# A change to a kernel

A Trainium2 kernel in raw Bass. Each change is traced through the code before it is run; then its result is given, and at the end why.

## The inputs

From the reference program:

~~~python
D_MODEL = 1024
BATCH = 1
SEQ = 1024
DEPTH = 1
CHUNK = 64
Q_BLOCK = 128
EPS = 1e-6
MIX_WIDTH = D_MODEL
SB_HEAD_DIM = 64
SB_HEADS = (MIX_WIDTH // 2) // SB_HEAD_DIM
SB_WIDTH = SB_HEADS * SB_HEAD_DIM
MLA_V = 64
MLA_HEADS = (MIX_WIDTH - SB_WIDTH) // MLA_V
MLA_WIDTH = MLA_HEADS * MLA_V
MLA_NOPE = 64
MLA_ROPE = 32
MLA_Q_RANK = 384
MLA_KV_RANK = 256
ROPE_THETA = 10000.0
IN_SPLITS = (SB_WIDTH, SB_WIDTH, SB_WIDTH, MLA_Q_RANK, MLA_KV_RANK, MLA_ROPE)
IN_WIDTH = sum(IN_SPLITS)
MEM_TOKENS = 256
MEM_HEADS = 4
MEM_HEAD_DIM = D_MODEL // MEM_HEADS
N_GROUPS = 4
EXPERTS_PER_GROUP = 4
N_EXPERTS = N_GROUPS * EXPERTS_PER_GROUP
EXPERT_TOP_K = 2
EXPERT_FF = 512
kernel_name = "hybrid_stickbreak_mla_mem_hmoe_layer"
~~~

The reference program's inputs, by name, type and shape:

~~~text
x: float32 [1, 1024, 1024]
mem: float32 [1, 256, 1024]
positions: int32 [1, 1024]
norm_mix_g: float32 [1024]
w_in: float32 [1024, 2208]
mla_q_norm_g: float32 [384]
w_uq: float32 [384, 768]
mla_kv_norm_g: float32 [256]
w_ukv: float32 [256, 1024]
mla_qn_g: float32 [64]
mla_qr_g: float32 [32]
mla_kn_g: float32 [64]
mla_kr_g: float32 [32]
sb_out_g: float32 [512]
mla_out_g: float32 [512]
w_o: float32 [1024, 1024]
norm_mem_g: float32 [1024]
mem_src_g: float32 [1024]
w_mq: float32 [1024, 1024]
w_mkv: float32 [1024, 2048]
mem_qhead_g: float32 [256]
mem_khead_g: float32 [256]
w_mo: float32 [1024, 1024]
norm_moe_g: float32 [1024]
w_group: float32 [1024, 4]
b_group: float32 [4]
w_router: float32 [1024, 16]
b_router: float32 [16]
w_gate: float32 [16, 1024, 512]
w_up: float32 [16, 1024, 512]
w_down: float32 [16, 512, 1024]
~~~

## The kernel

This version passes the check below. Parts that the changes do not touch are left out, as marked.

~~~python
import math
import numpy as np
import concourse.bass as bass
from concourse import mybir
from contextlib import ExitStack
F32 = mybir.dt.float32
F32R = mybir.dt.float32r
BF16 = mybir.dt.bfloat16
I32 = mybir.dt.int32
ACT = mybir.ActivationFunctionType
ALU = mybir.AluOpType
AX = mybir.AxisListType
P = 128
SEQ, DM, MEM = 1024, 1024, 256
# ... lines 15 to 29 left out
FC = FF // P
# ... lines 31 to 35 left out
STRIPS = P // TAIL
ROOM = P + TAIL
PIECE = DM // STRIPS
SLOTS = (2 * SEQ) // ROOM + NE + 2
TAB = SLOTS + 2
PARTS = 4
# ... lines 42 to 88 left out
    def add(kind, key, engine, n=2):
        for half in range(n):
# ... lines 91 to 140 left out
def moe_layer(nc, x, mem, positions, norm_mix_g, w_in, mla_q_norm_g, w_uq, mla_kv_norm_g, w_ukv,
# ... lines 142 to 149 left out
    for _, engine in ROUNDS:
# ... lines 151 to 158 left out
    with ctx:
# ... lines 160 to 169 left out
        psum = ctx.enter_context(nc.psum_tensor("psum", [P, 8, 512], F32))
# ... lines 171 to 274 left out
        xT = (over("rows_high", F32R, 46080, DC, P), over("rows_rest", F32R, 47104, DC, P))
        hrow = cut(48128, FF)
        hTe = (over("hidden_high", F32R, 48992, FC, P), over("hidden_rest", F32R, 49504, FC, P))
# ... lines 278 to 296 left out
        ident = small("ident", [P, P])
        before = small("before", [P, P])
# ... lines 299 to 369 left out
        share_t = cut(9376, TAB)
# ... lines 371 to 373 left out
        ysb_t = cut(9600, PIECE)
        h_t = cut(9856, P)
        hT_t = cut(9984, P)
        xg_t = cut(12864, PIECE)
# ... lines 378 to 483 left out
        s_st = [sem(f"{m}_loaded") for m in ("gate", "up", "down")]
# ... lines 485 to 487 left out
        s_go = sem("gather_allowed")
# ... lines 489 to 491 left out
        s_xh = sem("slot_rows_high_ready")
        s_xl = sem("slot_rows_rest_ready")
        s_gf = sem("gate_product")
        s_ua = sem("up_product")
        s_xgt = sem("tail_rows_gathered")
        s_si = sem("silu_ready")
        s_h = sem("expert_hidden_ready")
        s_ht = sem("expert_hidden_transposed")
        s_hth = sem("expert_hidden_high_ready")
        s_htl = sem("expert_hidden_rest_ready")
        s_y = sem("down_product")
        s_yo = sem("down_copied")
        s_ys = sem("sums_begun")
        s_ya = sem("expert_rows_added")
        s_yf = sem("expert_rows_free")
# ... lines 507 to 512 left out
        def bank(i):
            return psum[:, i, :]
# ... lines 515 to 532 left out
        def _(sp):
# ... lines 534 to 541 left out
            def load(e, part, cond=None):
                src = (w_gate, w_up, w_down)[part][bass.ds(e, 1), :, :].rearrange("e (k p) n -> p (e k) n", p=P)
                sp.dma_start(stage[part][:, :, :], src, cond=cond).then_inc(s_st[part], 16)
# ... lines 545 to 608 left out
            for k in range(2):
                for half in range(2):
                    sp.dma_start(w_kv[k][half], w_ukv[rows(k), 512 * half:512 * half + 512]).then_inc(s_wuq, 16)
            sp.wait_ge(s_o, N_UNITS)
            sp.dma_start(wo_raw[:, :, :], chunks(w_o, 0, DM)).then_inc(s_wo, 16)
            for h in range(HEADS):
                sp.wait_ge(s_ms, ROWS * (PAIRS + h // 2 + 1))
                sp.dma_start(wmq_raw[:, h, :], w_mq[rows(h), :]).then_inc(s_wmq[h], 16)
            def load_x(j):
                sp.dma_start(x_in[:, j % 2, :], x2[rows(ORDER[j]), :]).then_inc(s_x[j % 2], 16)
            sp.wait_ge(s_mo, N_UNITS)
            load_x(0)
            load_x(1)
            sp.wait_ge(s_spill, 16)
            sp.dma_start(mkT1.rearrange("p a b -> p (a b)"), mkT_dram).then_inc(s_mk1, 16)
            for j in range(2, T):
                sp.wait_ge(s_h1, 2 * (j - 2) + 1)
                load_x(j)
            sp.wait_ge(s_msq, T)
            sp.dma_start(moe_g, norm_moe_g.partition_broadcast(P)).then_inc(s_moeg, 16)
            sp.wait_ge(s_om, 2 * T)
            for i in range(4):
                sp.dma_start(mvo_raw[:, 2 * i:2 * i + 2, :],
                             mvo_dram[:, 2 * DM * i:2 * DM * (i + 1)].rearrange("p (a b) -> p a b", a=2)).then_inc(s_mvo[i], 16)
            for j in range(T):
                if j == T - 2:
                    sp.wait_ge(s_mq, T)
                    load(0, 0)
                    load(0, 1)
                sp.wait_ge(s_tn, j + 1)
                sp.dma_start(tn_dram[rows(ORDER[j]), :], tn).then_inc(s_tnd, 16)
                sp.dma_start(out2[rows(ORDER[j]), :].rearrange("p (a b) -> p a b", a=DC),
                             h2[:, :, rows(ORDER[j])]).then_inc(s_ys, 16)
            sp.wait_ge(s_mop, T)
            load(0, 2)
            sp.wait_ge(s_plan, 1)
            n_slots = sp.value_load(ends_i[0:1, NE - 1:NE], min_val=NE, max_val=SLOTS - 1)
            def next_weights(part, rests_done, tail_made, e, new):
                if part == 1:
                    sp.wait_ge(s_ua, tail_made)
                sp.wait_ge(s_lo[part], rests_done)
                if part != 1:
                    sp.wait_ge((s_gf, s_ua, s_y)[part], tail_made)
                load(e, part, new > 0)
            def plan(s):
                return (sp.value_load(eidt[0:1, bass.ds(s, 1)], min_val=0, max_val=NE - 1),
# ... lines 655 to 668 stand in the diff
            sp.wait_ge(s_ys, FIRST_ROWS)
        @block.gpsimd
        def _(pool):
            do = Steps(pool, s_pool)
            INV = (np.float32(THETA) ** (-(np.arange(HALF, dtype=np.float32) * np.float32(2.0) / np.float32(ROPE)))).astype(np.float32)
            do(pool.memset(ident[:, :], 0.0))
            do(pool.memset(ones[:, :], 1.0))
            for j in range(HALF):
                do(pool.memset(invf[:, j:j + 1], float(INV[j])))
            do.settle()
            do(pool.affine_select(out=ident[:, :], in_=ident[:, :], compare_op=ALU.not_equal, fill=1.0,
                                  base=0, pattern=[[-1, P]], channel_multiplier=1))
            do(pool.affine_select(out=before[:, :], in_=ones[:, :], compare_op=ALU.is_gt, fill=0.0,
                                  base=0, pattern=[[1, P]], channel_multiplier=-1))
            do(pool.iota(nums[:, 0:NE], pattern=[[1, NE]], base=0, channel_multiplier=0))
            do(pool.iota(nums[:, NE:NE + T - 1], pattern=[[ROOM, T - 1]], base=ROOM, channel_multiplier=0))
            do(pool.iota(nums[:, NE + T:NE + 2 * T], pattern=[[P, T]], base=0, channel_multiplier=1))
            do(pool.iota(eidt[:, :], pattern=[[1, SLOTS]], base=0, channel_multiplier=0))
            do.settle()
            do(pool.tensor_copy(tie4[:, :], nums[:, 0:EG]))
            do(pool.tensor_copy(thr[:, :], nums[:, NE:NE + T - 1]))
            do(pool.tensor_copy(tokf[:, :], nums[:, NE + T:NE + 2 * T]))
            do(pool.tensor_copy(slotf[:, :], eidt[:, :]))
            do.settle()
            do(pool.tensor_scalar(tok1[:, :], tokf[:, :], 1.0, None, ALU.add))
            do(pool.tensor_scalar(tie4[:, :], tie4[:, :], -1.0, float(EG), ALU.mult, ALU.add))
            do(pool.tensor_scalar(pad_row[:, :], tokf[:, 0:1], float(SEQ + 1), None, ALU.add))
            do(pool.memset(v_ahead[0:1, 0, :], 0.0))
            do(pool.memset(tiny[:, :], 0.0), s_const)
            for n in range(ROWS * N_UNITS):
                u, r, a = row("sb", n)
                t = GRP * UNITS["sb"][u][1] + r
                block_ = f_sb[:, n % FAILS, t * P:(t + 1) * P]
                pool.wait_ge(s_f, n + 1)
                pool.affine_select(out=block_, in_=block_, compare_op=ALU.is_gt, fill=1.0, base=0,
                                   pattern=[[-1, P]], channel_multiplier=1).then_inc(s_fm, 1)
            def last_heads():
                t = T - 1
                qf, kf, sq = qfs[t % 3], kfs[t % 3], t % 2
                rope = qf[:, :, NOPE:QK]
                a, b = rope[:, :, 0:HALF], rope[:, :, HALF:ROPE]
                ab, ba, keep = (rtmp[:, i, :].rearrange("p (h c) -> p h c", h=HEADS) for i in range(3))
                def spread(c, n):
                    return rst[:, c:c + HEADS].unsqueeze(2).to_broadcast([P, HEADS, n])
                def of_tile(v):
                    return v[:, t, :].unsqueeze(1).to_broadcast([P, HEADS, HALF])
# ... lines 715 to 741 left out
                do.settle()
                do(pool.tensor_tensor(a, keep, ba, ALU.subtract))
                do(pool.tensor_tensor(b, b, of_tile(cos), ALU.mult))
                do.settle()
                do(pool.tensor_tensor(b, b, ab, ALU.add), s_qkf)
            last_heads()
            pool.wait_ge(s_qkf, T)
            whole = rtmp[:, 4, :].bitcast(I32)
            do(pool.iota(whole, pattern=[[1, P]], base=0, channel_multiplier=0))
            do.settle()
            do(pool.tensor_copy(lane, whole), s_lane)
            do(pool.tensor_copy(slot_no, whole[:, 0:TAB]), s_lane)
            do.settle()
            do(pool.tensor_scalar(lane_t, lane[:, 0:TAIL], float(P), None, ALU.add), s_lane)
            pool.wait_ge(s_idx0, 1)
            pool.wait_ge(s_tnd, 16 * T)
            pool.wait_ge(s_ys, FIRST_ROWS)
            def pick(column, n):
                pool.tensor_copy(idx[:, 0:n], idx_all[:, column, 0:n].rearrange("p a b -> p (a b)")).then_inc(s_ic, 1)
            def fetch(token):
                pool.indirect_dma_start(out=xg, out_offset=None, in_=tn_dram,
                                        in_offset=bass.IndirectOffsetOnAxis(ap=token, axis=0)).then_inc(s_xg, 16)
            def fetch_tail(piece):
                pool.indirect_dma_start(out=xg_t, out_offset=None, in_=tn_dram.rearrange("s (i n) -> (s i) n", i=STRIPS),
                                        in_offset=bass.IndirectOffsetOnAxis(ap=piece, axis=0)).then_inc(s_xgt, 16)
            def add_rows():
                pool.indirect_dma_start(out=out2, out_offset=bass.IndirectOffsetOnAxis(ap=idx[:, 1:2], axis=0),
                                        in_=ysb, in_offset=None, bounds_check=SEQ - 1, oob_is_err=False,
                                        compute_op=ALU.add).then_inc(s_ya, 16)
            def add_tail():
                pool.indirect_dma_start(out=out2.rearrange("s (i n) -> (s i) n", i=STRIPS),
                                        out_offset=bass.IndirectOffsetOnAxis(ap=idx[:, 3:4], axis=0),
                                        in_=ysb_t, in_offset=None, bounds_check=STRIPS * SEQ - 1, oob_is_err=False,
                                        compute_op=ALU.add).then_inc(s_ya, 16)
            fetch(idx[:, 0:1])
            pool.wait_ge(s_idx, 1)
            fetch_tail(idx_all[:, 1, 2:3])
            pool.wait_ge(s_xt, 2)
            fetch(idx_all[:, 1, 0:1])
            n_slots = pool.value_load(ends_i[0:1, NE - 1:NE], min_val=NE, max_val=SLOTS - 1)
            pool.sem_inc(s_yf, 1)
            with pool.Fori(0, n_slots) as s:
                column = pool.snap(s + 2)
                pool.wait_ge(s_xt, 3 * s + 5)
                pick(bass.ds(column, 1), 4)
                pool.wait_ge(s_ic, s + 1)
# ... lines 788 to 799 stand in the diff
            tails_fetched = pool.snap(16 * n_slots + 16)
            all_split = pool.snap(2 * n_slots + 2)
            for part in range(2):
                pool.wait_ge(s_lo[part], all_split)
            pool.wait_ge(s_xg, all_fetched)
            pool.wait_ge(s_xgt, tails_fetched)
        @block.scalar
        def _(act):
            do = Steps(act, s_act)
            with nc.allow_non_contiguous_dma(reason="small gain vectors laid along the partitions"):
                act.dma_start(gx[:, :], norm_mix_g.rearrange("(c p) -> p c", p=P)).then_inc(s_gx, 16)
                act.dma_start(gmem[:, :], mem_src_g.rearrange("(c p) -> p c", p=P)).then_inc(s_gcol, 16)
            def empty(key, dst, src):
                i = ROUND[key]
                act.wait_ge(s_t, i + 1)
                do(act.activation(dst, src, ACT.Copy), s_te["act"])
            def squares(n):
                if n < T:
                    act.wait_ge(s_xin[n % XIN], 16 * (n // XIN + 1))
                else:
                    act.wait_ge(s_mem[n - T], 16)
                do(act.activation(junk_b[:, 0:DM], tile_in(n), ACT.Square, scale=DM ** -0.5,
                                  accum_out=ms[:, n:n + 1]), s_sq)
                do.settle()
            def tile_in(n):
                return xin[:, n % XIN, :] if n < T else mem_in[:, n - T, :]
            def first_normed(half):
                act.wait_ge(s_rr, 1)
                cols = slice(512 * half, 512 * half + 512)
                do(act.activation(tile_in(0)[:, cols], tile_in(0)[:, cols], ACT.Copy, scale=rr[:, 0:1]), s_xn)
            def normed(n):
                act.wait_ge(s_rr, n + 1 if n < 2 else n // 2 + 2)
                do(act.activation(tile_in(n), tile_in(n), ACT.Copy, scale=rr[:, n:n + 1]), s_xn)
            def input_high(key, dst, halves_=range(2)):
                for half in halves_:
                    i = ROUND[(*key, half)]
                    act.wait_ge(s_t, i + 1)
                    do(act.activation(dst[:, 4 * half:4 * half + 4, key[1] * P:(key[1] + 1) * P],
                                      bank(i % 2).rearrange("p (a b) -> p a b", a=4), ACT.Copy), s_hh)
            def weight_high(g, ks=range(DC)):
                gain = gx if g < IN_GROUPS else gmem
                for k in ks:
                    if g == 0:
                        act.wait_ge(s_w0[k // 2], 16)
                    else:
                        act.wait_ge(s_wld[g % 2][k // 4], 16 * ((g + 1) // 2))
                    do(act.activation(w_split[g][0][:, k, :], w_raw[g][:, k, :], ACT.Copy, scale=gain[:, k:k + 1]), s_wh)
# ... lines 847 to 853 left out
            def down_taken(g, i):
                src = product_of(g, i)
                if g == 3:
                    mean_square(src[:, 0:QR], QR, i)
                    do(act.activation(cn_q[:, i % 2, :], src[:, 0:QR], ACT.Copy), s_pc["act"])
                else:
                    mean_square(src[:, 0:KVR], KVR, T + i)
                    mean_square(src[:, KVR:KVR + ROPE], ROPE, 2 * T + i)
                    do(act.activation(cn_kv[:, i % 2, :], src[:, 0:KVR], ACT.Copy))
                    do(act.activation(kr_all[:, i, :], src[:, KVR:KVR + ROPE], ACT.Copy), s_pc["act"])
            def down_turned(kind, i):
# ... lines 865 to 867 left out
                for c in range(n):
                    do(act.activation(cT[:, first + c, i * P:(i + 1) * P], bank(j % 2)[:, c * P:(c + 1) * P], ACT.Copy,
                                      scale=gcq[:, first + c:first + c + 1]), s_te["act"] if c == n - 1 else None)
            def mem_key_taken(g, i):
# ... lines 872 to 874 left out
                do(act.activation(k_raw[:, i, 512 * (g - IN_GROUPS):512 * (g - IN_GROUPS + 1)], src, ACT.Copy), s_pc["act"])
# ... lines 876 to 910 left out
            for i in range(T):
                p, half = i % 4, i // 4
                do(act.activation(qT[:, p, 512 * half:512 * half + 512], product_of(1, i), ACT.Copy), s_pc["act"])
# ... lines 914 to 959 left out
            def mem_key_turned(m):
                for half in range(2):
# ... lines 962 to 964 left out
                    for c in range(2):
                        do(act.activation(mkT0[:, 4 * half + c:4 * half + 4:2, m * P:(m + 1) * P], src[:, :, c, :], ACT.Copy,
# ... lines 967 to 986 left out
            def mvo_taken(n):
                act.wait_ge(s_pr, FIRST_OF[MO] + n + 1)
                do(act.activation(mvo0[:, n // 2, 512 * (n % 2):512 * (n % 2) + 512], mvo_bank(n), ACT.Copy), s_pc["act"])
            def attention(kind, bufs, s_done, one):
# ... lines 991 to 1000 left out
                for u in range(N_UNITS):
# ... lines 1002 to 1008 left out
                    for j in range(-1, blocks(kind, u)):
# ... lines 1010 to 1016 left out
                        if kind == "mla" and u >= PAIRS and j in (2, 5):
# ... lines 1018 to 1020 left out
                            do(act.activation(wo_split[0][:, c, :], wo_raw[:, c, :], ACT.Copy, scale=gmix[:, c:c + 1]), s_woh)
# ... lines 1022 to 1024 left out
            def up_turned(kind, i):
                for half in range(2):
                    j = ROUND[(kind, i, half)]
                    act.wait_ge(s_t, j + 1)
                    do(act.activation((mkT_h if kind == "kf" else mqT_h)[0:QK, 4 * half:4 * half + 4, i * P:(i + 1) * P],
                                      bank(j % 2)[0:QK, :].rearrange("p (a b) -> p a b", a=4), ACT.Copy,
                                      scale=gk96[0:QK, 0:1] if kind == "kf" else 1.0), s_te["act"])
            for i in range(T):
                if i < T:
# ... lines 1034 to 1040 left out
                    for half in range(2):
# ... lines 1042 to 1044 left out
                        do(act.activation(kf[:, hs, 0:NOPE], kv[:, :, 0:NOPE], ACT.Copy, scale=rkv))
                        do(act.activation(v_mla[:, i, 4 * half * HD:(4 * half + 4) * HD].rearrange("p (a b) -> p a b", a=4),
                                          kv[:, :, NOPE:NOPE + HD], ACT.Copy, scale=rkv), s_q3 if half else None)
                if i >= 2:
                    up_turned("kf", i - 2)
                if i < T:
# ... lines 1051 to 1053 left out
                    for half in range(2):
# ... lines 1055 to 1057 left out
                        do(act.activation(qf[:, hs, :], src, ACT.Copy, scale=rq), s_q3 if half else None)
# ... lines 1059 to 1074 left out
            def mix_high_and_square(j):
                do(act.activation(mix_of(0, j), mixT[:, :, tile_of(j)], ACT.Copy), s_mxh)
# ... lines 1077 to 1080 left out
            def wide(key2, dst, sem_=None):
                for half in range(2):
                    i = ROUND[(*key2, half)]
                    act.wait_ge(s_t, i + 1)
                    do(act.activation(dst[:, 4 * half:4 * half + 4, :].rearrange("p a b -> p (a b)"), bank(i % 2), ACT.Copy),
# ... lines 1086 to 1097 left out
            def high(s, part, used, steps=range(PARTS)):
                n = (DC if part < 2 else FC) // PARTS
                act.wait_ge(s_st[part], 16 * s + 16)
                if used is not None:
                    act.wait_ge(used, s)
                for c in steps:
                    k = slice(n * c, n * c + n)
                    act.activation(split[part][0][:, k, :], stage[part][:, k, :], ACT.Copy).then_inc(s_hi[part], 1)
            act.wait_ge(s_t, LAST["mla", N_UNITS - 1] + 1)
            act.wait_ge(s_pos, 32)
            for j in range(T):
# ... lines 1109 to 1119 left out
                do(act.activation(wmq_split[0][:, j, :], wmq_raw[:, j, :], ACT.Copy, scale=ghq[:, j:j + 1]), s_wqh)
# ... lines 1121 to 1130 left out
            def query_copied(j, half):
# ... lines 1132 to 1136 left out
                do(act.activation(mq_sb[:, cols], pair(1)[:, cols], ACT.Copy), s_mqo)
            def mvo_high(cs):
                for c in cs:
                    act.wait_ge(s_mvo[c // 2], 16)
                    do(act.activation(mvo_split[0][:, c, :], mvo_raw[:, c, :], ACT.Copy), s_mvh)
# ... lines 1142 to 1170 left out
                    query_copied(j + 1, half)
                if j >= 1:
                    strips_copied(j - 1)
            act.wait_ge(s_t, ROUND[("router", T - 3, 0)] + 1)
            wide(("mqT", T - 1), mqT)
            exponentials(T - 1, mp_last)
            act.wait_ge(s_mop, T - 1)
            wide(("pT", T - 1), mpT[0], s_mph)
            act.wait_ge(s_h2, T - 1)
            mean_square_of(T - 2, m2[:, 0:1], s_h2q)
            wide(("tT", T - 2), tT)
            high(0, 0, None, (0, 1))
            strips_copied(T - 2)
            high(0, 0, None, (2, 3))
            def last_squares(half):
                act.wait_ge(s_h2, T + half)
                do(act.activation(junk_b[:, 0:512].rearrange("p (a b) -> p a b", a=4),
                                  mixT[:, 4 * half:4 * half + 4, tile_of(T - 1)], ACT.Square, scale=DM ** -0.5,
                                  accum_out=m2_last[:, half:half + 1]), s_h2q)
                do.settle()
            last_squares(0)
            wide_half(("tT", T - 1), tT, 0)
            last_squares(1)
            wide_half(("tT", T - 1), tT, 1)
            strips_copied(T - 1)
            act.wait_ge(s_rt, 1)
            act.wait_ge(s_hg, 2)
            do(act.activation(tn, tn, ACT.Copy, scale=rt2[:, 0:1]), s_tn)
            act.wait_ge(s_mop, T)
            high(0, 1, None, (0, 1))
            act.wait_ge(s_lgd, 1)
            do(act.activation(s4[:, 2, :, :], s4[:, 1, :, :], ACT.Exp), s_ex)
            do(act.activation(rsm[:, 8, :], rsm[:, 7, :], ACT.Exp), s_ex)
            def rows_high(s):
                for half in range(2):
                    act.wait_ge(s_xt, 3 * s + 1 + half)
                    act.activation(xT[0][:, 4 * half:4 * half + 4, :].rearrange("p a b -> p (a b)"), bank(half),
                                   ACT.Copy).then_inc(s_xh, 1)
            high(0, 1, None, (2, 3))
            do(act.activation(m4[:, 0:1], m4[:, 0:1], ACT.Silu))
            act.wait_ge(s_ys, FIRST_ROWS)
            rows_high(0)
            act.wait_ge(s_ends, 1)
            n_slots = act.value_load(ends_i[0:1, NE - 1:NE], min_val=NE, max_val=SLOTS - 1)
            with act.Fori(0, n_slots) as s:
                act.wait_ge(s_gf, 2 * s + 1)
# ... lines 1217 to 1239 stand in the diff
            do = Steps(dve, s_dve)
            def one(ins, sem_=None):
                do(ins, sem_)
                do.settle()
            def rsqrt(y, v, sem_=None):
                n = v.shape[-1]
                w = nwt[:, 0:n]
                one(dve.tensor_scalar(y.bitcast(I32), v.bitcast(I32), -0.5, float(0x5F3759DF), ALU.mult, ALU.add))
                def squared_times_v():
                    if n == 1:
                        one(dve.scalar_tensor_tensor(out=w, in0=y, scalar=v, in1=y, op0=ALU.mult, op1=ALU.mult))
                    else:
                        one(dve.tensor_tensor(w, y, y, ALU.mult))
                        one(dve.tensor_tensor(w, w, v, ALU.mult))
                for three in (-3.0, -12.0):
                    squared_times_v()
                    one(dve.scalar_tensor_tensor(out=y, in0=w, scalar=three, in1=y, op0=ALU.add, op1=ALU.mult))
                squared_times_v()
                one(dve.tensor_scalar(w, w, -0.5 / 4096.0, 1.5 / 16.0, ALU.mult, ALU.add))
                one(dve.tensor_tensor(y, y, w, ALU.mult), sem_)
            def rotate(v, cos_, sin_):
                n = v.shape[1]
                a, b = v[:, :, 0:HALF], v[:, :, HALF:ROPE]
                t0, t1, t2 = (rtmp[:, i, 0:n * HALF].rearrange("p (a b) -> p a b", a=n) for i in range(3))
                do(dve.tensor_tensor(t0, a, cos_, ALU.mult))
                do(dve.tensor_tensor(t1, b, sin_, ALU.mult))
                one(dve.tensor_tensor(t2, a, sin_, ALU.mult))
                do(dve.tensor_tensor(a, t0, t1, ALU.subtract))
                one(dve.tensor_tensor(b, b, cos_, ALU.mult))
                one(dve.tensor_tensor(b, b, t2, ALU.add))
            def rstds(pair_, n=None):
                dve.wait_ge(s_sq, 2 * pair_ + 2 if n is None else n + 1)
                c = slice(2 * pair_, 2 * pair_ + 2) if n is None else slice(n, n + 1)
                one(dve.tensor_scalar(ms[:, c], ms[:, c], EPS, None, ALU.add))
                rsqrt(rr[:, c], ms[:, c], s_rr)
            def input_rest(key, split_, halves_=range(2)):
                for half in halves_:
                    i = ROUND[(*key, half)]
                    v = (slice(None), slice(4 * half, 4 * half + 4), slice(key[1] * P, (key[1] + 1) * P))
                    dve.wait_ge(s_hh, 2 * key[1] + half + 1 + (2 * T if key[0] == "mem" else 0))
                    do(dve.tensor_tensor(split_[1][v], bank(i % 2).rearrange("p (a b) -> p a b", a=4),
                                         split_[0][v].bitcast(F32), ALU.subtract), s_te["dve"])
            def weight_rest(g, ks=range(DC)):
                gain = gx if g < IN_GROUPS else gmem
                for k in ks:
                    dve.wait_ge(s_wh, DC * g + k + 1)
# ... lines 1286 to 1602 left out
            for i in range(1, P // STRIP):
                here = ident[:, STRIP * i:STRIP * i + NG + NE]
                one(dve.tensor_tensor(choose, ident[:, 0:NG + NE] if i == 1 else choose, here, ALU.add), s_cho)
# ... lines 1606 to 1777 left out
            dve.wait_ge(s_ys, FIRST_ROWS)
            hit = junk[:, 0:2 * T * TAB].rearrange("p (c s) -> p c s", c=2 * T)
            for c in range(2):
                v = slice(c * T, c * T + T)
                one(dve.tensor_tensor(hit[:, v, :], slot_no.unsqueeze(1).to_broadcast([P, T, TAB]),
                                      adrf[:, 1, v].unsqueeze(2).to_broadcast([P, T, TAB]), ALU.is_equal))
                for i, factor in enumerate((tok1[:, :], share_high[:, v].bitcast(F32), share_rest[:, v])):
                    do(dve.tensor_tensor(table_at[:, v, i, :], hit[:, v, :], factor.unsqueeze(2).to_broadcast([P, T, TAB]),
                                         ALU.mult))
                for v in (slice(c * T, c * T + T // 2), slice(c * T + T // 2, c * T + T)):
                    do(dve.tensor_tensor(onehot[:, v, :], lane.unsqueeze(1).to_broadcast([P, T // 2, P]),
                                         adrf[:, 0, v].unsqueeze(2).to_broadcast([P, T // 2, P]), ALU.is_equal), s_ab)
            do(dve.tensor_tensor(onehot_t[:, :, :], lane_t.unsqueeze(1).to_broadcast([P, 2 * T, TAIL]),
                                 adrf[:, 0, :].unsqueeze(2).to_broadcast([P, 2 * T, TAIL]), ALU.is_equal), s_ab)
            def rows_rest(s):
                for half in range(2):
                    v = slice(4 * half, 4 * half + 4)
                    dve.wait_ge(s_xh, 3 * s + 1 + half)
                    dve.tensor_tensor(xT[1][:, v, :], bank(half).rearrange("p (a b) -> p a b", a=4),
                                      xT[0][:, v, :].bitcast(F32), ALU.subtract).then_inc(s_xl, 1)
            rows_rest(0)
            one(dve.tensor_tensor(slot_cmp, slotf[:, :].unsqueeze(2).to_broadcast([P, SLOTS, NE]), along(ends, SLOTS), ALU.is_ge))
            one(dve.tensor_reduce(expert_of, slot_cmp, AX.X, ALU.add))
            one(dve.tensor_scalar(expert_of, expert_of, float(NE - 1), None, ALU.min))
            do(dve.tensor_copy(eidt[:, :], expert_of))
            one(dve.tensor_tensor(newt[:, 1:SLOTS], expert_of[:, 1:SLOTS], expert_of[:, 0:SLOTS - 1], ALU.not_equal), s_plan)
            dve.wait_ge(s_tab, 1)
            found = bank(6)[:, 0:TAB]
            do(dve.tensor_scalar(idx_all[:, :, 0], found, -1.0, 0.0, ALU.add, ALU.max))
            pads = above.rearrange("p a b -> p (a b)")[:, 0:SLOTS]
            one(dve.tensor_scalar(pads, found[:, 0:SLOTS], 0.0, pad_row[:, 0:1], ALU.is_equal, ALU.mult))
            do(dve.scalar_tensor_tensor(out=idx_all[:, 2:TAB, 1], in0=found[:, 0:SLOTS], scalar=-1.0, in1=pads,
                                        op0=ALU.add, op1=ALU.add))
            for i in range(STRIPS):
                do(dve.tensor_copy(table_t[TAIL * i:TAIL * i + TAIL, :], bank(7)[0:TAIL, 0:3 * TAB]))
            do.settle()
            do(dve.tensor_scalar(pads_t, table_t[:, 0:SLOTS], 0.0, float(STRIPS * SEQ + STRIPS), ALU.is_equal, ALU.mult))
            one(dve.tensor_scalar(piece_t, table_t[:, 0:TAB], float(STRIPS), -float(STRIPS), ALU.mult, ALU.add))
            do(dve.scalar_tensor_tensor(out=idx_all[:, 2:TAB, 3], in0=piece_t[:, 0:SLOTS], scalar=strip[:, 0:1], in1=pads_t,
                                        op0=ALU.add, op1=ALU.add))
            one(dve.tensor_scalar(idx_all[:, 1:TAB, 2], piece_t[:, 0:TAB - 1], 0.0, strip[:, 0:1], ALU.max, ALU.add), s_idx)
            rest(0, 1, (0, 1))
            one(dve.tensor_copy(share, bank(6)[:, TAB:2 * TAB]))
            one(dve.tensor_tensor(share, share, bank(6)[:, 2 * TAB:3 * TAB], ALU.add))
            one(dve.tensor_tensor(share_t, table_t[:, TAB:2 * TAB], table_t[:, 2 * TAB:3 * TAB], ALU.add))
            rest(0, 1, (2, 3))
# ... lines 1824 to 1840 stand in the diff
        @block.tensor
        def _(pe):
            def begin(key):
                i = ROUND[key]
                if i >= 2:
                    engine, count = EMPTIED[i - 2]
                    pe.wait_ge(s_te[engine], count)
                return bank(i % 2)
            def turn(key, blocks):
                dst = begin(key)
                at = 0
                for src in blocks:
                    rows = src.shape[-1]
                    mm = pe.transpose(dst[0:rows, at:at + P], src, ident[:, :])
                    at += P
                mm.then_inc(s_t, 1)
            def product(dst, pairs_, sem_=None):
                n = len(pairs_)
                for i, (a, b) in enumerate(pairs_):
                    mm = pe.matmul(dst, a, b, start=(i == 0), stop=(i == n - 1))
                if sem_ is not None:
                    mm.then_inc(sem_, 1)
            def halves(pair_, lhs, rhs, sem_, n=DC):
                for half in range(2):
                    product(bank(2 * pair_ + half), [(lhs(k), rhs(k, half)) for k in range(n)],
                            sem_ if half else None)
            def split_product(dst, n, lhs, rhs, sem_=None, ks=None, ready=None):
                for k in (range(n) if ks is None else ks):
                    if ready is not None:
                        pe.wait_ge(s_wl, ready + k + 1)
                    for i, (a, b) in enumerate(((0, 0), (0, 1), (1, 0))):
                        mm = pe.matmul(dst, lhs(a, k), rhs(b, k), start=(k == 0 and i == 0), stop=(k == n - 1 and i == 2))
                if sem_ is not None:
                    mm.then_inc(sem_, 1)
            def project(g, i, ks=range(DC)):
                m = FIRST_OF[g] + i
                if m >= 6 and 0 in ks:
                    pe.wait_ge(*copied(m - 6))
                full = s_pr if DC - 1 in ks else None
                ready = DC * g if i == 0 else None
                dst = product_bank(m)
                if g in (1, 2):
                    p, half = i % 4, i // 4
                    split_product(dst, DC, lambda a, k: w_split[g][a][:, k, p * P:(p + 1) * P],
                                  lambda b, k: hn[b][:, k, 512 * half:512 * half + 512], full, ks, ready)
                elif g in (7, 8):
# ... lines 1887 to 1923 left out
            for p in range(PAIRS):
                mm = pe.transpose(dst[:, p * T:(p + 1) * T], v_last[:, p * P:(p + 1) * P], ident[0:T, 0:T])
# ... lines 1926 to 1970 left out
            def attention(kind, rows, bufs, s_full, s_free, s_ready, s_prod, s_copied, scores, value, between):
# ... lines 1972 to 2008 left out
                for u in range(N_UNITS):
# ... lines 2010 to 2013 left out
                    for j in range(nj):
                        r0 = max(0, j - GRP * g)
                        for a in range(2):
                            dst = begin((kind, u, j, a))
                            for r in range(r0, GRP):
                                mm = pe.transpose(dst[:, r * P:(r + 1) * P], rows(u, r, a)[:, j * P:(j + 1) * P], ident[:, :])
# ... lines 2020 to 2227 left out
            def rows_in(s):
                pe.wait_ge(s_xg, 16 * s + 16)
                for half in range(2):
                    for c in range(4):
                        at = (4 * half + c) * P
                        mm = pe.transpose(bank(half)[:, c * P:(c + 1) * P], xg[:, at:at + P], ident[:, :])
                    mm.then_inc(s_xt, 1)
            def weights(s, part, half):
                pe.wait_ge(s_lo[part], 2 * s + half + 1)
            def tail_rows_by(part, dst):
                for k in range(DC):
                    at = P * (k % 2) + TAIL * (k // 2)
                    for i in range(STRIPS):
                        mm = pe.matmul(dst[TAIL * i:TAIL * i + TAIL, 0:P], xT_t[:, at:at + TAIL],
                                       stage[part][:, k, P * i:P * i + P], start=(k == 0), stop=(k == DC - 1))
                return mm
            def tail_down():
                for k in range(FC):
                    for i in range(STRIPS):
                        mm = pe.matmul(bank(3)[TAIL * i:TAIL * i + TAIL, 0:PIECE], hT_t[:, TAIL * k:TAIL * k + TAIL],
                                       stage[2][:, k, PIECE * i:PIECE * i + PIECE], start=(k == 0), stop=(k == FC - 1))
                return mm
            pe.wait_ge(s_te["dve"], EMPTIED[ROUND[("rank", 0, 0)]][1])
            table(range(T // 2))
            rows_in(0)
            table(range(T // 2, 2 * T))
            pe.wait_ge(s_ab, 7)
            for c in range(2 * T):
                mm = pe.matmul(bank(7)[0:TAIL, 0:3 * TAB], onehot_t[:, c, :], table_at[:, c, :, :].rearrange("p a s -> p (a s)"),
                               start=(c == 0), stop=(c == 2 * T - 1))
            mm.then_inc(s_tab, 1)
            pe.wait_ge(s_ends, 1)
            n_slots = pe.value_load(ends_i[0:1, NE - 1:NE], min_val=NE, max_val=SLOTS - 1)
            with pe.Fori(0, n_slots) as s:
                pe.wait_ge(s_xl, 2 * s + 2)
                rows = lambda a, k: xT[a][:, k, :]
                for part in range(2):
                    weights(s, 0, part)
                    split_product(bank(2), DC, rows, lambda b, k: split[0][b][:, k, :], s_gf if part else None,
                                  range(4 * part, 4 * part + 4))
                pe.wait_ge(s_xgt, 16 * s + 16)
                for c in range(2):
                    mm = pe.transpose(bank(4)[:, (2 + c) * P:(3 + c) * P], xg_t[:, c * P:(c + 1) * P], ident[:, :])
                mm.then_inc(s_xt, 1)
                for part in range(2):
# ... lines 2273 to 2294 stand in the diff
                    for half in range(2):
# ... lines 2296 to 2301 stand in the diff
        "mla_qn_g", "mla_qr_g", "mla_kn_g", "mla_kr_g", "sb_out_g", "mla_out_g", "w_o", "norm_mem_g",
        "mem_src_g", "w_mq", "w_mkv", "mem_qhead_g", "mem_khead_g", "w_mo", "norm_moe_g", "w_group",
        "b_group", "w_router", "b_router", "w_gate", "w_up", "w_down"]
def kernel(**inputs):
    import numpy as _np
    import concourse.bacc as _bacc
    from concourse import mybir as _mybir
    from concourse.bass_utils import run_bass_kernel_spmd as _run
    nc = _bacc.Bacc("TRN2", target_bir_lowering=False, num_devices=1)
    arrays, args = {}, []
    for name in _INS:
        a = _np.ascontiguousarray(inputs[name])
        arrays[f"in_{name}"] = a
        args.append(nc.dram_tensor(f"in_{name}", a.shape, _mybir.dt.from_np(a.dtype), kind="ExternalInput").ap())
    out = nc.dram_tensor("layer_out", (1, SEQ, DM), F32, kind="ExternalOutput").ap()
    moe_layer(nc, *args, out)
    r = _run(nc, [arrays], core_ids=[0])
    return r.results[0]["layer_out"]
~~~

## The check

Each version is built for the chip and then run in the instruction-level simulator with its race detector on. The run must end, and the outputs must be finite and agree with the reference within bounds. A version can fail by a data race, a semaphore race, a deadlock, NaN or inf, wrong values, a read of memory that it has not written, or a refusal by the build. The simulator fills memory that was never written with NaN and refuses most reads of bytes that still belong to an earlier tile.

## Change 1, to the kernel above

~~~diff
--- before.py
+++ after.py
@@ -655,14 +655,14 @@
                         sp.value_load(newt[0:1, bass.ds(s, 1)], min_val=0, max_val=1))
             e, new = plan(1)
             next_weights(0, 2, 2, e, new)
-            next_weights(1, 2, 1, e, new)
+            next_weights(1, 2, 2, e, new)
             last = sp.snap(n_slots - 1)
             with sp.Fori(0, last) as s:
                 e, new = plan(s + 1)
-                next_weights(2, 2 * s + 2, 3 * s + 1, e, new)
+                next_weights(2, 2 * s + 2, 3 * s + 3, e, new)
                 e, new = plan(s + 2)
                 next_weights(0, 2 * s + 4, 2 * s + 4, e, new)
-                next_weights(1, 2 * s + 4, 2 * s + 3, e, new)
+                next_weights(1, 2 * s + 4, 2 * s + 4, e, new)
             all_added = sp.snap(32 * n_slots)
             sp.wait_ge(s_ya, all_added)
             sp.sem_inc(s_end, 1)
@@ -788,12 +788,12 @@
                 pool.sem_inc(s_go, 1)
                 fetch(idx[:, 0:1])
                 fetch_tail(idx[:, 2:3])
-                pool.wait_ge(s_yo, 3 * s + 1)
+                pool.wait_ge(s_yo, 3 * s + 2)
+                pool.sem_inc(s_go, 1)
+                add_rows()
+                pool.wait_ge(s_yo, 3 * s + 3)
                 pool.sem_inc(s_go, 1)
                 add_tail()
-                pool.wait_ge(s_yo, 3 * s + 3)
-                pool.sem_inc(s_go, 1)
-                add_rows()
                 pool.wait_ge(s_ya, 32 * s + 32)
                 pool.sem_inc(s_yf, 1)
             all_fetched = pool.snap(16 * n_slots + 32)
@@ -1217,23 +1217,22 @@
                 act.activation(hrow, bank(2), ACT.Silu).then_inc(s_si, 1)
                 act.wait_ge(s_xt, 3 * s + 3)
                 act.activation(xT_t, bank(4)[:, 2 * P:4 * P], ACT.Copy).then_inc(s_xh, 1)
-                high(s, 2, None, (0, 1))
+                high(s, 2, None)
+                act.wait_ge(s_ht, 2 * s + 1)
+                act.activation(hTe[0][:, :, :].rearrange("p a b -> p (a b)"), bank(5), ACT.Copy).then_inc(s_hth, 1)
                 act.wait_ge(s_gf, 2 * s + 2)
                 act.activation(h_t, bank(4)[:, 0:P], ACT.Silu).then_inc(s_si, 1)
-                high(s, 2, None, (2, 3))
-                act.wait_ge(s_ht, 2 * s + 1)
-                act.activation(hT_t, bank(2)[:, 0:P], ACT.Copy).then_inc(s_hth, 1)
                 rows_high(s + 1)
                 act.wait_ge(s_ht, 2 * s + 2)
-                act.activation(hTe[0][:, :, :].rearrange("p a b -> p (a b)"), bank(5), ACT.Copy).then_inc(s_hth, 1)
-                act.wait_ge(s_yf, s + 1)
-                act.wait_ge(s_y, 3 * s + 1)
-                act.activation(ysb_t, bank(3)[:, 0:PIECE], ACT.Copy).then_inc(s_yo, 1)
+                act.activation(hT_t, bank(2)[:, 0:P], ACT.Copy).then_inc(s_hth, 1)
                 high(s + 1, 0, None)
                 high(s + 1, 1, None, (0,))
+                act.wait_ge(s_yf, s + 1)
                 for half in range(2):
-                    act.wait_ge(s_y, 3 * s + 2 + half)
+                    act.wait_ge(s_y, 3 * s + 1 + half)
                     act.activation(ysb[:, 512 * half:512 * half + 512], bank(6 + half), ACT.Copy).then_inc(s_yo, 1)
+                act.wait_ge(s_y, 3 * s + 3)
+                act.activation(ysb_t, bank(3)[:, 0:PIECE], ACT.Copy).then_inc(s_yo, 1)
                 high(s + 1, 1, None, (1, 2, 3))
         @block.vector
         def _(dve):
@@ -1824,17 +1823,18 @@
             n_slots = dve.value_load(ends_i[0:1, NE - 1:NE], min_val=NE, max_val=SLOTS - 1)
             with dve.Fori(0, n_slots) as s:
                 rest(s, 2, (0, 1, 2))
-                dve.wait_ge(s_si, 2 * s + 2)
+                dve.wait_ge(s_si, 2 * s + 1)
                 dve.wait_ge(s_ua, 2 * s + 1)
-                dve.scalar_tensor_tensor(out=h_t, in0=h_t, scalar=share_t[:, bass.ds(s, 1)], in1=bank(5)[:, 0:P],
-                                         op0=ALU.mult, op1=ALU.mult).then_inc(s_h, 1)
-                dve.wait_ge(s_ua, 2 * s + 2)
                 dve.scalar_tensor_tensor(out=hrow, in0=hrow, scalar=share[:, bass.ds(s, 1)],
                                          in1=bank(3), op0=ALU.mult, op1=ALU.mult).then_inc(s_h, 1)
-                rows_rest(s + 1)
-                dve.wait_ge(s_hth, 2 * s + 2)
+                dve.wait_ge(s_hth, 2 * s + 1)
                 dve.tensor_tensor(hTe[1][:, :, :], bank(5).rearrange("p (a b) -> p a b", a=FC),
                                   hTe[0][:, :, :].bitcast(F32), ALU.subtract).then_inc(s_htl, 1)
+                dve.wait_ge(s_si, 2 * s + 2)
+                dve.wait_ge(s_ua, 2 * s + 2)
+                dve.scalar_tensor_tensor(out=h_t, in0=h_t, scalar=share_t[:, bass.ds(s, 1)], in1=bank(4)[:, P:2 * P],
+                                         op0=ALU.mult, op1=ALU.mult).then_inc(s_h, 1)
+                rows_rest(s + 1)
                 rest(s, 2, (3,))
                 rest(s + 1, 0, range(PARTS))
                 rest(s + 1, 1, range(PARTS))
@@ -2273,22 +2273,18 @@
                     weights(s, 1, part)
                     split_product(bank(3), DC, rows, lambda b, k: split[1][b][:, k, :], s_ua if part else None,
                                   range(4 * part, 4 * part + 4))
-                    if part == 0:
-                        pe.wait_ge(s_xh, 3 * s + 3)
-                        pe.wait_ge(s_st[0], 16 * s + 16)
-                        tail_rows_by(0, bank(4)).then_inc(s_gf, 1)
-                        pe.wait_ge(s_st[1], 16 * s + 16)
-                        tail_rows_by(1, bank(5)).then_inc(s_ua, 1)
+                pe.wait_ge(s_xh, 3 * s + 3)
+                pe.wait_ge(s_st[0], 16 * s + 16)
+                tail_rows_by(0, bank(4)[:, 0:P]).then_inc(s_gf, 1)
                 pe.wait_ge(s_h, 2 * s + 1)
-                pe.transpose(bank(2)[:, 0:P], h_t, ident[:, :]).then_inc(s_ht, 1)
-                rows_in(s + 1)
-                pe.wait_ge(s_h, 2 * s + 2)
                 for c in range(FC):
                     mm = pe.transpose(bank(5)[:, c * P:(c + 1) * P], hrow[:, c * P:(c + 1) * P], ident[:, :])
                 mm.then_inc(s_ht, 1)
-                pe.wait_ge(s_hth, 2 * s + 1)
-                pe.wait_ge(s_st[2], 16 * s + 16)
-                tail_down().then_inc(s_y, 1)
+                pe.wait_ge(s_st[1], 16 * s + 16)
+                tail_rows_by(1, bank(4)[:, P:2 * P]).then_inc(s_ua, 1)
+                rows_in(s + 1)
+                pe.wait_ge(s_h, 2 * s + 2)
+                pe.transpose(bank(2)[:, 0:P], h_t, ident[:, :]).then_inc(s_ht, 1)
                 pe.wait_ge(s_htl, s + 1)
                 for part in range(2):
                     weights(s, 2, part)
@@ -2296,6 +2292,9 @@
                         split_product(bank(6 + half), FC, lambda a, k: hTe[a][:, k, :],
                                       lambda b, k: split[2][b][:, k, 512 * half:512 * half + 512],
                                       s_y if part else None, range(2 * part, 2 * part + 2))
+                pe.wait_ge(s_hth, 2 * s + 2)
+                pe.wait_ge(s_st[2], 16 * s + 16)
+                tail_down().then_inc(s_y, 1)
 def prod_count(kind, u):
     return sum(2 * blocks(kind, v) for v in range(u + 1))
 _INS = ["x", "mem", "positions", "norm_mix_g", "w_in", "mla_q_norm_g", "w_uq", "mla_kv_norm_g", "w_ukv",
~~~

### Trace

1. Hunks in order.
   - SP: part 1 loads now wait s_ua 2 and then 2s+4; part 2 loads wait s_y 3s+3.
   - Pool: add_rows follows s_yo 3s+2, and add_tail follows s_yo 3s+3.
   - ACT: all four steps of high(s,2) run together, then the hTe[0] copy from bank 5, then Silu of h_t from bank 4 [0:128]. After these come rows_high(s+1), the hT_t copy from bank 2, the two ysb halves from banks 6 and 7, and last ysb_t from bank 3.
   - DVE: hrow is multiplied first (bank 3), then hTe[1] is made (bank 5), then h_t is multiplied with in1 = bank 4 [128:256] instead of bank 5.
   - PE: the tail gate goes to bank 4 [0:128] after the whole up product. Then come the hrow transposes to bank 5, the tail up to bank 4 [128:256], rows_in(s+1), the h_t transpose to bank 2, the down product, and tail_down to bank 3.

2. Counts, slot 0.
   - s_gf: main 1, tail 2. ACT waits 1 for hrow and 2 for h_t.
   - s_ua: main 1, tail 2. DVE waits 1, then 2.
   - s_h: hrow 1, h_t 2. PE waits 1 before the bank 5 transposes and 2 before the h_t transpose.
   - s_ht: bank 5 is 1, bank 2 is 2, matching ACT. s_hth: hTe[0] is 1 (DVE waits 1), hT_t is 2 (PE waits 2 before tail_down).
   - s_y: halves 1 and 2, tail 3. s_yo: halves 1 and 2, tail 3, matching Pool.
   For slot 3 the same formulas give s_gf 7/8, s_h 7/8, s_y 10/11/12 and s_yo 10/11/12. Every renamed wait meets the event it now means.

3. Can the new order hang? PE in slot s needs s_h 2s+1, which needs s_si 2s+1 and s_ua 2s+1, both signalled earlier. ACT reaches s_ht 2s+1 after high(s,2), which needs only stage[2]. ACT then waits for rows_in(s+1), which on PE follows the tail up and needs st[1] at 16s+16 and the gathered rows. Pool fetches the rows of slot s+1 before slot s needs them. DVE gives h_t after ACT's Silu, and PE's down product follows. No cycle appears in the printed lines. The body of `rest` is left out, but its steps keep their order.

4. Loads. At SP's trip s, part 2 for slot s+1 waits s_y 3s+3, which is the tail_down that reads stage[2]. Part 1 for slot s+2 waits s_ua 2s+4, the tail up of slot s+1, its last reader. Part 0 is unchanged, with s_gf 2s+4 still the tail gate. One load before the loop, one by the first next_weights and n-1 in the loop give n+1 loads, so high(n,0) on the last trip finds its 16n+16.

5. Bank 3 across slots: may PE write the up product of slot s+1 while ACT still reads ysb_t? The product waits weights(s+1,1,0), that is s_lo[1] at 2s+3. Only step 0 of high(s+1,1) comes before the ysb_t copy; steps 1 to 3 are behind it. Two s_lo values per four steps (all_split is 2n+2) suggest the first half needs step 1. ACT is strict FIFO, so the copy precedes it. The exact increment in `rest` is left out; by this reading bank 3 is ordered.

6. Bank 2: the h_t transpose waits s_h 2s+2, whose DVE line follows hrow's own s_si. ACT's read of the gate product is over. Banks 6 and 7: in slot s+1 PE writes them after s_htl s+2, which follows ACT work that comes after the ysb copies. Both close.

7. Bank 5: ACT copies after s_ht 2s+1 and DVE reads after s_hth 2s+1. The next writer is slot s+1's transpose, behind s_h 2s+3, issued by DVE after that read. Ordered.

8. Bank 4, accumulation. `tail_rows_by(1, bank(4)[:, P:2 * P])` has start=True at k = 0. Per the Trainium skill's PSUM page this clears written-bits over the bank's quadrants but not data. The gate group [0:128] is complete, so its values survive. The xg_t half [256:512] was copied before s_xh 3s+3. Values are sound.

9. Bank 4, concurrent access. PE's lines from the tail gate on:
   `tail_rows_by(0, bank(4)[:, 0:P]).then_inc(s_gf, 1)`, `pe.wait_ge(s_h, 2 * s + 1)`, the four bank 5 transposes with s_ht, `pe.wait_ge(s_st[1], 16 * s + 16)`, then `tail_rows_by(1, bank(4)[:, P:2 * P])`.
   ACT's reader is `act.activation(h_t, bank(4)[:, 0:P], ACT.Silu)`, after s_ht 2s+1 and s_gf 2s+2. Does any PE wait imply that this Silu has finished? s_h 2s+1 comes from DVE's hrow line, which needs s_si 2s+1, the hrow Silu only. The h_t Silu gives s_si 2s+2, used by DVE's second multiply and reaching PE as s_h 2s+2, after the tail up. s_st[1] comes from a load whose conditions concern earlier slots. Nothing orders the two.

10. Timing, slot 0. PE signals s_ht = 1 and at once starts 32 matmuls (8 k by 4 strips) into bank 4. ACT wakes on the same s_ht = 1, copies 512 columns of bank 5, then reads bank 4. The Silu cannot start before s_ht, so it is never safely ahead of PE by design, and it likely falls inside the tail up. The columns are disjoint, but bank and all four quadrants are the same. The PSUM page states that a TensorE write and a ScalarE read in one bank and quadrant collide even at disjoint columns. The replaced code put the tail up in bank 5, so ACT's read of bank 4 had no such partner.

11. Remaining accesses of bank 4. DVE's read of [128:256] waits s_ua 2s+2 and s_si 2s+2, so both PE and ACT are done. The xg_t transposes of slot s+1 come behind s_h 2s+2. Only the pair in step 9 is open. Operands are legal: DVE takes h_t and the share column from SBUF and one tensor from PSUM.

12. Weighing. Counts, loads, values and liveness hold. The one fault is an unordered PE write and ACT read of bank 4, present in every slot from slot 0, with both sides released by the same semaphore. The forecast is a PSUM bank conflict reported as a data race. The remaining doubt is whether the detector looks at banks or only at overlapping bytes.

Verdict before the run: it fails with a data race (chance of passing: 20 in 100).

### Result

The version failed with a data race.

~~~text
PsumBankConflict: PSUM bank conflict (core 0): Activation READ(psum) and the earlier PE WRITE(psum) both use PSUM bank 4, partitions 0-31, and nothing orders them: the earlier instruction is PE instruction #4304 and engine Activation is only synchronized with PE instructions through #4291.
Prior Instruction I-11182 :  PE Matmult out=[dt.float32@psum_set+2176:[[4096, 32], [1, 128]]] in=[dt.float32@up_stage_90_set+1536:[[4096, 128], [1, 128]], dt.float32@arena_set+13280:[[50720, 128], [1, 32]]] start_tensor_calc=False stop_tensor_calc=False tile_size=(128, 32) tile_position=(0, 0) 
Current Instruction I-3033 : ACT Activation wait:S[gate_product]>=R[Activation_tmp_3030] out=[dt.float32@arena_set+9856:[[50720, 128], [1, 128]]] in=[dt.float32@psum_set+2048:[[4096, 128], [1, 128]], 0, 1, 0] func=ActivationFunctionType.Silu  update:S[silu_ready]++1
~~~

## Trying a fix

Step 9 found this pair: the ACT read of bank 4 is the `h_t` Silu, waiting on `gate_product`, and PE instruction #4304, at psum offset 2176, is a tail-up matmul. ACT is synchronized only through #4291. Bank 3 is already released to PE by `s_h` 2s+1, so the tail up needs no new wait there.

~~~diff
--- before.py
+++ after.py
@@ -1833,5 +1833,5 @@
                 dve.wait_ge(s_si, 2 * s + 2)
                 dve.wait_ge(s_ua, 2 * s + 2)
-                dve.scalar_tensor_tensor(out=h_t, in0=h_t, scalar=share_t[:, bass.ds(s, 1)], in1=bank(4)[:, P:2 * P],
+                dve.scalar_tensor_tensor(out=h_t, in0=h_t, scalar=share_t[:, bass.ds(s, 1)], in1=bank(3)[:, 0:P],
                                          op0=ALU.mult, op1=ALU.mult).then_inc(s_h, 1)
                 rows_rest(s + 1)
@@ -2282,5 +2282,5 @@
                 mm.then_inc(s_ht, 1)
                 pe.wait_ge(s_st[1], 16 * s + 16)
-                tail_rows_by(1, bank(4)[:, P:2 * P]).then_inc(s_ua, 1)
+                tail_rows_by(1, bank(3)[:, 0:P]).then_inc(s_ua, 1)
                 rows_in(s + 1)
                 pe.wait_ge(s_h, 2 * s + 2)
~~~

Bank 4 has no PE write left beside the Silu. In bank 3, DVE's `hrow` read precedes the tail up through `s_h` 2s+1, and its `h_t` read precedes `tail_down` through `s_h` 2s+2. No count changes and no wait is added, so no new deadlock arises. The doubt is the next slot's up product against the `ysb_t` copy, which rests on left-out `rest` lines. Overall a pass is likely. Chance of passing: 87 in 100.

The patched version passed the check.

The run confirms that no unordered pair is left in bank 4 and that bank 3 takes the tail up without a new conflict; the patched version was not run on a chip. It cures the fault and adds no wait, so the `h_t` Silu may still overlap the tail up. It gives up only the placing of the tail up in bank 4. A PE wait for `s_si` at 2s+2 before the tail up is another place to mend.

## Why change 1 failed

The deciding rule is in the message and in the Trainium skill's PSUM page: a PE write and an ACT read in one bank and quadrant need ordering even at disjoint columns. That page measures an error and wrong reads on trn2, so on a chip this version can end with that error or wrong values when the two overlap (not run).

Before change 1 the tail up went to bank 5, so ACT's read of the tail gate in bank 4 had no PE write beside it.

The trace in hindsight. The forecast was right. Step 9 decided it by asking which PE wait implies that the `h_t` Silu has ended; step 10 applied the bank and quadrant rule. One phrase of step 12 is false: the two sides are not released by the same semaphore. ACT waits `s_ht` and `s_gf`, while PE raises `s_ht` itself and waits only `s_h` 2s+1 and `s_st[1]` before the tail up. The forecast does not rest on it. Step 5 rested on the left-out body of `rest` for the `s_lo` increments; the patched version's pass shows no conflict there. Step 6 did not follow bank 2 on to the next gate product; `pe.wait_ge(s_hth, 2 * s + 2)` before `tail_down()` orders that. The result settles step 12's doubt: the checker compares banks and partitions, since the two column ranges, 0 to 127 and 128 to 255, do not overlap.

To carry over. When a change moves a matmul output into a bank that ACT or DVE also accesses, check that each of their accesses to the same quadrants of that bank is ordered by waits before or after the new write, whatever the columns.
